# A change to a kernel

A Trainium2 kernel in raw Bass. Each change is traced through the code before it is run; then its result is given, and at the end why.

## The inputs

From the reference program:

~~~python
D_MODEL = 1024
BATCH = 1
SEQ = 1024
DEPTH = 2
DEC_BATCH = 1
DEC_SEQ = 64
PAST_LEN = 1024
CHUNK = 64
D_MIX = D_MODEL
A_WIDTH = D_MIX // 2
A_BLOCKS = 8
A_BLOCK_W = A_WIDTH // A_BLOCKS
CONV_W = 4
LRU_C = 8.0
B_HEAD_DIM = 64
B_WIDTH = D_MIX // 4
B_HEADS = B_WIDTH // B_HEAD_DIM
IDX_HEADS = 8
IDX_DIM = 32
TOPK_MAX = 256
C_HALF = 32
C_HEAD_DIM = 2 * C_HALF
C_WIDTH = D_MIX // 4
C_HEADS = C_WIDTH // C_HEAD_DIM
Q_BLOCK = 128
EPS = 1e-6
IN_SIZES = (A_WIDTH, A_WIDTH, B_WIDTH, B_WIDTH, B_WIDTH, B_WIDTH, IDX_HEADS * IDX_DIM, IDX_DIM, IDX_HEADS,
            C_WIDTH, C_WIDTH, C_WIDTH, C_WIDTH)
D_IN = sum(IN_SIZES)
kernel_name = 'hybrid_rglru_dsa_diffattn_stream_step'
~~~

The reference program's inputs, by name, type and shape:

~~~text
x_prompt: float32 [1, 1024, 1024]
x_sample: float32 [1, 64, 1024]
cache_a_conv: float32 [2, 1, 3, 512]
state_a_h: float32 [2, 1, 512]
cache_b_k: float32 [2, 1, 1024, 4, 64]
cache_b_v: float32 [2, 1, 1024, 4, 64]
cache_b_kidx: float32 [2, 1, 1024, 32]
cache_c_k: float32 [2, 1, 1024, 4, 64]
cache_c_v: float32 [2, 1, 1024, 4, 64]
norm_pre: float32 [2, 1024]
norm_post: float32 [2, 1024]
w_in: float32 [2, 1024, 3368]
w_out: float32 [2, 1024, 1024]
a_conv_w: float32 [2, 4, 512]
a_conv_b: float32 [2, 512]
a_rg_w: float32 [2, 8, 64, 64]
a_rg_b: float32 [2, 512]
a_in_w: float32 [2, 8, 64, 64]
a_in_b: float32 [2, 512]
a_lambda: float32 [2, 512]
c_lam_q1: float32 [2, 32]
c_lam_k1: float32 [2, 32]
c_lam_q2: float32 [2, 32]
c_lam_k2: float32 [2, 32]
c_subln: float32 [2, 64]
~~~

## The kernel

This version passes the check below. Parts that the changes do not touch are left out, as marked.

~~~python
import concourse.bass as bass
from concourse import mybir
from contextlib import ExitStack
DEPTH = 2
P = 128
DM = 1024
KT = DM // P
NPR, NSA = 1024, 64
N = NPR + NSA
NT = 9
SAMPLE = NT - 1
PAST = 1024
AW = 512
AJ = AW // P
TAPS = 4
AXW = (TAPS - 1) + NPR + (TAPS - 1) + NSA
ACW = AXW - (TAPS - 1)
AS0 = NPR + TAPS - 1
HB, DB = 4, 64
HC, DC = 4, 64
CHALF = 32
HI, DI = 8, 32
TOPK = 256
EPS = 1e-6
LRU_C = 8.0
BW = 256
UW = 256
BANK = 512
LOWEST = -3.4028234663852886e38
MASKED = -1e30
UNITS = ["iq", "ik", "ax0", "ax1", "ag0", "ag1", "ck", "cq", "bk", "bq", "bv", "bg", "cv", "cg"]
RING = 2
C_CONVW, C_CONVB, C_RB, C_IB, C_LAM, C_BUF, C_H0 = 0, 16, 20, 24, 28, 32, 44
C_GPRE, C_INIT, C_LAMV, C_SUB = 48, 56, 58, 58 + 4 * CHALF
C_N = C_SUB + DC
def rows(t):
    return P if t < SAMPLE else NSA
def width(t):
    return P * (t + 1) if t < SAMPLE else PAST + NSA
def pieces(w):
    return [(c, min(BANK, w - c)) for c in range(0, w, BANK)]
def even_pieces(w):
    n = -(-w // BANK)
    return [(w // n * i, BANK * i, w // n) for i in range(n)]
TOKENS = [(0, 384), (384, 384), (768, 320)]
FBANKS = 4
GATE = [(0, 364), (364, 364), (728, 363)]
TMG = [(0, 2), (2, 4), (4, 6), (6, 8), (8, 9)]
SCORED = [t for t in range(NT) if width(t) > TOPK]
SC0, _at = {}, 0
for _t in SCORED:
    SC0[_t] = _at
    _at += width(_t)
SCW = _at
IXW = SCW // 2 + N
ORDER = [2, SAMPLE, 3, 0, 1, 4, 5, 6, 7]
BITS = 31
SPLITS = [8, 8, BITS - 16]
FIRST_PROJ = 3
BACKLOG = 4
YTR = 2
def schedule():
    units = [(t, kind, h) for t in ORDER for kind in "CB" for h in range(4)]
    steps = []
    per = 8
    waiting = []
    finish = []
    def qk(i):
        return [("qk", i, m) for m in range(2 if units[i][1] == "C" else 1)]
    def some_proj():
        if not waiting:
            return []
        n, q = waiting.pop(0)
        return [("proj", n, q)] + ([("square", n)] if q == 3 else [])
    steps += qk(0)
    for i, (t, kind, h) in enumerate(units):
        nk = -(-width(t) // P)
        groups = [("tr", i, g) for g in range(-(-nk // 4))]
        nxt = qk(i + 1) if i + 1 < len(units) else []
        fill = []
        if i >= per * (ORDER.index(SAMPLE) + 1) + FIRST_PROJ and (kind == "C" or len(waiting) > BACKLOG):
            fill = some_proj()
        steps += nxt[:1]
        pv = [("pv", i - 1)] if i else []
        if len(groups) == 1:
            steps += pv
        if finish:
            steps.append(("rows", finish.pop(0)))
        steps += nxt[1:] + fill + groups[:1]
        if fill and fill[-1][0] == "square":
            finish.append(fill[-1][1])
        if len(groups) > 1:
            steps += pv
        steps += groups[1:]
        if i % per == YTR and i >= per:
            steps.append(("ytr", i // per - 1))
            waiting += [(i // per - 1, q) for q in range(4)]
    steps.append(("pv", len(units) - 1))
    steps += [("rows", n) for n in finish]
    while waiting:
        f = some_proj()
        steps += f + ([("rows", f[-1][1])] if len(f) > 1 else [])
    steps.append(("ytr", NT - 1))
    waiting += [(NT - 1, q) for q in range(4)]
    while waiting:
        f = some_proj()
        steps += f + ([("rows", f[-1][1])] if len(f) > 1 else [])
    return units, steps
def front():
    def mm(u, s, p):
        return [("mm", u, s, p, k) for k in range(KT)]
    steps = [("xt", 0), ("xt", 1), ("xt", 2)] + mm("iq", 0, 0) + [("xt", 3)] + mm("iq", 1, 0)
    steps += [("xt", 4), ("xt", 5)] + mm("iq", 0, 1) + [("xt", 6), ("xt", 7), ("xt", 8)] + mm("iq", 1, 1)
    steps += mm("iq", 0, 2) + mm("iq", 1, 2)
    for p in range(3):
        steps += mm("ik", 0, p)
    todo = [k for u in UNITS[2:6] for s in range(2) for p in range(3) for k in mm(u, s, p)]
    steps += todo[:KT]
    todo = todo[KT:]
    steps += [("iw",), ("iqs", SCORED[0], 0), ("iqs", SCORED[0], 1)]
    credit = 0.0
    for t in SCORED:
        w = min(width(t), PAST)
        for h in range(HI):
            steps.append(("ix", t, h))
            credit += 0.25 + w / 960 - w / 2400
            if h in (3, 5) and t != SCORED[-1]:
                steps.append(("iqs", SCORED[SCORED.index(t) + 1], h // 4))
            while credit > 0.64 and todo:
                steps.append(todo.pop(0))
                credit -= 0.64
    steps.append(("ixr",))
    steps += todo
    steps += [("ga", j, g, p) for j in range(AJ) for g in range(2) for p in range(3)]
    steps += [k for u in UNITS[6:10] for s in range(2) for p in range(3) for k in mm(u, s, p)]
    return steps + [("tm", u, g) for u in UNITS[10:] for g in range(len(TMG))]
ATT, STEPS = schedule()
FRONT = front()
MAPS = [s for s in STEPS if s[0] == "qk"]
SLOT = {k: n for n, k in enumerate(MAPS)}
RINGJOB = {k: n for n, k in enumerate([("fm",) + s[1:4] if s[0] == "mm" else s for s in FRONT
                                       if s[0] in ("ga", "tm") or (s[0] == "mm" and s[4] == 0)])}
XJOB = {k: n for n, k in enumerate([s for s in FRONT if s[0] in ("xt", "iw", "iqs", "ix", "ixr")])}
UNIT_END = {u: ("fm", u, 1, 2) for u in UNITS[:10]} | {u: ("tm", u, len(TMG) - 1) for u in UNITS[10:]}
UNIT_END["ik"] = ("fm", "ik", 0, 2)
TJOB = {k: n for n, k in enumerate([s for s in STEPS if s[0] in ("tr", "ytr")])}
def groups_of(i):
    return -(-(-(-width(ATT[i][0]) // P)) // 4)
def build(nc, x0, w_in, acst, gate_w, npost, w_out, ckT, kidxT, vcache,
          y, o_k, o_ik, o_v, o_conv, o_h):
    f32, bf16, i32, u16 = mybir.dt.float32, mybir.dt.bfloat16, mybir.dt.int32, mybir.dt.uint16
    ALU = mybir.AluOpType
    ACT = mybir.ActivationFunctionType
    X = mybir.AxisListType.X
    ctx = ExitStack()
    with ctx:
        f32r = mybir.dt.float32r
        room = [nc.sbuf_base]
        def region(name, cols):
            at = (room[0] + 31) // 32 * 32
            room[0] = at + 4 * cols
            return nc.alloc_sbuf_tensor_at(name, [P, cols], f32, offset=at), at
        def rounded(name, cols, at):
            return nc.alloc_sbuf_tensor_at(name, [P, cols], f32r, offset=at)
        def sb(name, cols, dt=f32):
            at = (room[0] + 31) // 32 * 32
            room[0] = at + cols * (2 if dt == bf16 else 4)
            return nc.alloc_sbuf_tensor_at(name, [P, cols], dt, offset=at)
# ... lines 169 to 187 left out
        sm = sb("sm", 256)
        smi = sb("smi", 32, i32)
# ... lines 190 to 202 left out
        tall = r_vg[:, AJ * ACW:2 * AJ * ACW]
        ax = [r_ax[:, j * AXW:(j + 1) * AXW] for j in range(AJ)]
# ... lines 205 to 218 left out
        unsel = {t: ixh[:, SC0[t]:SC0[t] + width(t)] for t in SCORED}
        eqs = ixh[:, SCW:SCW + N]
        eqn = r_ix[:, :].bitcast(u16)[:, SCW + N:SCW + 2 * N]
        sc = {t: r_sc[:, SC0[t]:SC0[t] + width(t)] for t in SCORED}
# ... lines 223 to 234 left out
        cnt, need = sm[:, 104:111], sm[:, 112:119]
        bitf = sm[:, 120:121]
# ... lines 237 to 245 left out
        sso, rso = sm[:, 176:178], sm[:, 178:180]
        hl = sm[:, 184:192].rearrange("p (j g) -> p j g", j=AJ)
        cvl = sm[:, 192:216].rearrange("p (j g c) -> p j g c", j=AJ, g=2)
        lamp = sm[:, 216:217]
        v, smask, cb, kb = smi[:, 0:7], smi[:, 7:14], smi[:, 14:21], smi[:, 21:28]
        bitv = smi[:, 28:29]
        lamjunk = sb("lamjunk", CHALF)
        sub2 = sb("sub2", DC)
        ps = ctx.enter_context(nc.psum_tensor("ps", [P, 8 * BANK], f32))
        slot_ap = [ps[:, 0:3 * BANK], ps[:, 3 * BANK:6 * BANK]]
        tbank = ps[:, 6 * BANK:7 * BANK]
        obank = ps[:, 7 * BANK:7 * BANK + DC]
        mixb = ps[:, 2 * BANK:4 * BANK].rearrange("p (s b) -> p s b", s=2)
        SEMS = []
        def sem(name):
            s = ctx.enter_context(nc.semaphore(name))
            SEMS.append(s)
            return s
# ... lines 264 to 279 left out
        conv_done, cvl_done = sem("conv_done"), sem("cvl_done")
        sp_e, sp_ready = sem("sp_e"), sem("sp_ready")
        dve_step, pool_step = sem("dve_step"), sem("pool_step")
# ... lines 283 to 285 left out
        qc_ready, qb_ready, qp_zero = sem("qc_ready"), sem("qb_ready"), sem("qp_zero")
        decay_done, gx_done = sem("decay_done"), sem("gx_done")
        m2_ready, root_ready = sem("m2_ready"), sem("root_ready")
        u_ready, h_ready, ya_ready = sem("u_ready"), sem("h_ready"), sem("ya_ready")
        hl_ready = sem("hl_ready")
        sel_ready = sem("sel_ready")
        lam_s, lam_e, lam_ready = sem("lam_s"), sem("lam_e"), sem("lam_ready")
        negm_ready, comb_ready = sem("negm_ready"), sem("comb_ready")
        yh_ready, y_ready = sem("yh_ready"), sem("y_ready")
        yT_ready = sem("yT_ready")
        sso_ready, rso_ready, res_ready = sem("sso_ready"), sem("rso_ready"), sem("res_ready")
        xres_in = sem("xres_in")
        kc_in, wo_in, gpost_in = sem("kc_in"), sem("wo_in"), sem("gpost_in")
        stored, y_stored, ik_stored = sem("stored"), sem("y_stored"), sem("ik_stored")
        setup = ctx.enter_context(nc.semaphore("setup"))
        with nc.Block() as block:
            @block.vector
            def _(dve):
# ... lines 304 to 307 left out
                fold = r_xn[:, P:P + DI]
                nc.vector.tensor_tensor(fold, idr[:, 0:DI], idr[:, DI:2 * DI], ALU.add).then_inc(setup, 1)
                dve.wait_ge(setup, 6)
                nc.vector.tensor_tensor(fold, fold, idr[:, 2 * DI:3 * DI], ALU.add).then_inc(setup, 1)
                dve.wait_ge(setup, 7)
                nc.vector.tensor_tensor(fold, fold, idr[:, 3 * DI:4 * DI], ALU.add).then_inc(setup, 1)
                dve.wait_ge(setup, 8)
                for n, m in enumerate((selh, sell)):
# ... lines 316 to 319 left out
            @block.gpsimd
            def _(pool):
                nc.gpsimd.memset(ident[:, :], 0.0).then_inc(setup, 1)
                nc.gpsimd.memset(diagm[:, :], 0.0).then_inc(setup, 1)
                nc.gpsimd.memset(mhalf[:, :], -0.5)
                nc.gpsimd.memset(chunk[:, :], 0.0).then_inc(setup, 1)
                pool.wait_ge(setup, 3)
                nc.gpsimd.memset(chunk[0:64, 64:128], 1.0)
                nc.gpsimd.affine_select(out=ident[:, :], in_=ident[:, :], compare_op=ALU.not_equal, fill=1.0,
                                        base=0, pattern=[[-1, P]], channel_multiplier=1).then_inc(setup, 1)
                nc.gpsimd.affine_select(out=diagm[:, :], in_=diagm[:, :], compare_op=ALU.not_equal, fill=MASKED,
                                        base=0, pattern=[[-1, P]], channel_multiplier=1)
        def on_slot(key, w=3 * BANK, r=P):
            slot = slot_ap[SLOT[key] % 2][0:r, :]
            if ATT[key[1]][0] != SAMPLE and SLOT[key] % 2:
                slot = slot[:, BANK:]
            return slot[:, 0:min(w, slot.shape[1])]
        def wait_filled(eng, key):
            n = SLOT[key]
            eng.wait_ge(filled[n % 2], n // 2 + 1)
        def wait_drained(eng, key):
            n = SLOT[key]
            eng.wait_ge(drained[n % 2], n // 2 + 1)
        def drains(ins, key):
            return ins.then_inc(drained[SLOT[key] % 2], 1)
        def on_ring(key, w=BANK, r=P):
            b = RINGJOB[key] % FBANKS
            return ps[0:r, BANK * b:BANK * b + w]
        def wait_ring_filled(eng, key):
            n = RINGJOB[key]
            eng.wait_ge(ring_filled[n % FBANKS], n // FBANKS + 1)
        def wait_ring_drained(eng, key):
            n = RINGJOB[key]
            eng.wait_ge(ring_drained[n % FBANKS], n // FBANKS + 1)
        def drains_ring(ins, key):
            return ins.then_inc(ring_drained[RINGJOB[key] % FBANKS], 1)
        def wait_unit(eng, u, s):
            for p in range(len(TOKENS)):
                wait_ring_drained(eng, ("fm", u, s, p))
        def on_x(key, w=2 * BANK, r=P):
            b = FBANKS + 2 * (XJOB[key] % 2)
            return ps[0:r, BANK * b:BANK * b + w]
        def wait_x_filled(eng, key):
            n = XJOB[key]
            eng.wait_ge(x_filled[n % 2], n // 2 + 1)
        def wait_x_drained(eng, key):
            n = XJOB[key]
            eng.wait_ge(x_drained[n % 2], n // 2 + 1)
        def drains_x(ins, key):
            return ins.then_inc(x_drained[XJOB[key] % 2], 1)
        def tokens_ready(eng):
            for key in list(RINGJOB)[-FBANKS:]:
                wait_ring_drained(eng, key)
        def sample_v(kt, kind, h):
            col = {"B": 0, "C": 2}[kind] * BW + DB * h
            if kt < PAST // P:
                return vc[:, kt, (0 if kind == "B" else BW) + DB * h:(0 if kind == "B" else BW) + DB * (h + 1)], P
            return vg[0:NSA, SAMPLE, col:col + DB], NSA
# ... lines 378 to 426 left out
        for layer in range(DEPTH):
            x_from = y if layer else x0
            with nc.Block() as block:
                @block.sync
                def _(sp):
                    def load_x(t):
                        r0 = P * t
                        sp.dma_start(xt[t][0:rows(t), :], x_from[r0:r0 + rows(t), :]).then_inc(x_in[t], 16)
                    def load_unit(u):
                        if u >= RING:
                            wait_ring_filled(sp, UNIT_END[UNITS[u - RING]])
                        sp.dma_start(ring[u % RING], w_in[layer, u]).then_inc(w_ready[u % RING], 16)
                    load_x(0)
# ... lines 440 to 455 left out
                    sp.wait_ge(ikf_ready, 1)
                    sp.dma_start(o_ik[layer], ikf[0:DI, :]).then_inc(ik_stored, 16)
                    for u in range(3, len(UNITS)):
                        load_unit(u)
                    wait_ring_filled(sp, UNIT_END[UNITS[-1]])
                    sp.dma_start(kTc, ckT[layer]).then_inc(kc_in, 16)
                    sp.dma_start(vc, vcache[layer]).then_inc(kc_in, 16)
                    sp.wait_ge(cvl_done, 1)
                    sp.dma_start(o_conv[layer], sm[:, 192:216]).then_inc(stored, 16)
                    sp.wait_ge(hl_ready, 1)
                    sp.dma_start(o_h[layer], sm[:, 184:192]).then_inc(stored, 16)
                    wait_unit(sp, "bk", 0)
                    wait_unit(sp, "bk", 1)
                    sp.dma_start(o_k[layer, :, 0:2, :], qk[:, 4:6, :]).then_inc(stored, 16)
                    sp.dma_start(o_k[layer, :, 2:4, :], qk[:, 0:2, :]).then_inc(stored, 16)
                    tokens_ready(sp)
                    for n, c in enumerate((0, 2)):
                        sp.dma_start(o_v[layer, n, 0:NPR].rearrange("(t p) n -> p t n", p=P),
                                     vg[:, 0:SAMPLE, c * BW:(c + 1) * BW]).then_inc(stored, 16)
                        sp.dma_start(o_v[layer, n, NPR:N], vg[0:NSA, SAMPLE, c * BW:(c + 1) * BW]).then_inc(stored, 16)
                    last = max(i for i, (t, _, _) in enumerate(ATT) if t == SAMPLE)
                    def finish(n):
                        t = ORDER[n]
                        r, r0 = rows(t), P * t
                        if n >= 1:
                            sp.wait_ge(res_ready, n)
                        sp.dma_start(xres[0:r, :], x_from[r0:r0 + r, :]).then_inc(xres_in, 16)
                    def store(n):
                        t = ORDER[n]
                        r, r0 = rows(t), P * t
                        sp.wait_ge(res_ready, n + 1)
                        sp.dma_start(y[r0:r0 + r, :], res[0:r, :]).then_inc(y_stored, 16)
# ... lines 488 to 495 left out
                    sp.wait_ge(stored, 16 * 8)
                    sp.wait_ge(ik_stored, 16)
                @block.gpsimd
                def _(pool):
                    steps = [0]
                    def link(ins):
                        steps[0] += 1
                        ins.then_inc(pool_step, 1)
                        pool.wait_ge(pool_step, steps[0])
                    nc.gpsimd.memset(r_res[:, :], 0.0).then_inc(wg_zero, 1)
                    for t in range(NT):
                        r = rows(t)
                        pool.wait_ge(ss_ready, t + 1)
                        link(nc.gpsimd.tensor_scalar(rsx[0:r, t:t + 1], ssx[0:r, t:t + 1], 1.0 / DM, EPS,
                                                     ALU.mult, ALU.add))
                        nc.gpsimd.tensor_tensor(rsx[0:r, t:t + 1], rsx[0:r, t:t + 1], mhalf[0:r, 0:1],
                                                ALU.pow).then_inc(rs_ready, 1)
                    pool.wait_ge(cst_in, 16)
                    link(nc.gpsimd.tensor_scalar(sub2[:, :], cst[:, C_SUB:C_SUB + DC],
                                                 cst[:, C_INIT + 1:C_INIT + 2], None, ALU.mult))
                    wait_unit(pool, "ax1", 0)
                    wait_unit(pool, "ax1", 1)
                    for j in range(AJ):
                        nc.gpsimd.tensor_copy(cvl[:, j, 0, :], ax[j][:, NPR:NPR + 3])
                        ins = nc.gpsimd.tensor_copy(cvl[:, j, 1, :], ax[j][:, AXW - 3:AXW])
                    ins.then_inc(cvl_done, 1)
                    for j in range(AJ):
                        wait_ring_drained(pool, ("ga", j, 1, 2))
                        nc.gpsimd.tensor_tensor(ac[j], ac[j], tw[2 * (j % 2) + 1], ALU.mult).then_inc(gx_done, 1)
                        q = ax[j][:, 0:ACW]
                        pool.wait_ge(tanh_ready, j + 1)
                        nc.gpsimd.tensor_scalar(q, q, 1.0, None, ALU.add).then_inc(ez1_ready, 1)
                        pool.wait_ge(ez1_ready, j + 1)
                        nc.gpsimd.tensor_tensor(q, q, tw[2 * (j % 2)], ALU.mult).then_inc(decay_done, 1)
                    pool.wait_ge(gx_done, AJ)
                    pool.wait_ge(root_ready, 1)
                    for j in range(AJ):
                        nc.gpsimd.tensor_tensor(ac[j], ac[j], tw[j], ALU.mult).then_inc(u_ready, 1)
                    for j in range(AJ):
                        pool.wait_ge(h_ready, 2 * j + 2)
                        if j == 0:
                            wait_unit(pool, "ag1", 0)
                            wait_unit(pool, "ag1", 1)
                        nc.gpsimd.tensor_tensor(ag[:, j, 0:NPR], ag[:, j, 0:NPR], tw[j][:, 0:NPR], ALU.mult)
                        nc.gpsimd.tensor_tensor(ag[:, j, NPR:N], ag[:, j, NPR:N], tw[j][:, AS0:ACW],
                                                ALU.mult).then_inc(ya_ready, 1)
                    pool.wait_ge(sel_ready, len(SCORED))
                    nc.gpsimd.memset(qpc, 0.0)
                    nc.gpsimd.memset(qpb, 0.0).then_inc(qp_zero, 1)
                    pool.wait_ge(qp_zero, 1)
                    for u in ("cq", "bq"):
                        wait_unit(pool, u, 0)
                        wait_unit(pool, u, 1)
                    def pad_c(n):
                        t, r = ORDER[n], rows(ORDER[n])
# ... lines 551 to 620 left out
                def _(act):
# ... lines 622 to 633 left out
                    def evac_fm(u, s, p):
                        key = ("fm", u, s, p)
                        wait_ring_filled(act, key)
                        c0, cn = TOKENS[p]
                        src = on_ring(key, cn)
                        if u == "iq":
                            nc.scalar.activation(iq3[0][:, s, c0:c0 + cn], src, ACT.Copy).then_inc(high_ready, 1)
                            return
                        if u == "ik":
                            ins = nc.scalar.activation(ikf[0:DI, c0:c0 + cn], src[0:DI, :], ACT.Copy)
                            if p == len(TOKENS) - 1:
                                ins.then_inc(ikf_ready, 1)
                            nc.scalar.activation(iwT[:, c0:c0 + cn], src[3 * DI:3 * DI + HI, :], ACT.Copy)
                            nc.scalar.activation(iks[0:3 * DI, c0:c0 + cn], src[0:3 * DI, :], ACT.Copy)\
                              .then_inc(high_ready, 1)
                            return
                        if u[:2] == "ax":
                            j = 2 * int(u[2]) + s
                            pn = min(cn, NPR - c0)
                            ins = nc.scalar.activation(ax[j][:, 3 + c0:3 + c0 + pn], src[:, 0:pn], ACT.Copy)
                            if pn < cn:
                                ins = nc.scalar.activation(ax[j][:, AXW - NSA:AXW], src[:, pn:cn], ACT.Copy)
                        elif u[:2] == "ag":
                            j = 2 * int(u[2]) + s
                            ins = nc.scalar.activation(ag[:, j, c0:c0 + cn], src, ACT.Silu)
                        else:
                            scale = {"cq": CHALF ** -0.5, "bq": DB ** -0.5}.get(u, 1.0)
                            ins = nc.scalar.activation(qk[:, QK0[u] + s, c0:c0 + cn], src, ACT.Copy, scale=scale)
                        drains_ring(ins, key)
                    def weights_out():
                        key = ("iw",)
                        wait_x_filled(act, key)
                        nc.scalar.activation(sm[:, 32:32 + SAMPLE * HI], on_x(key, SAMPLE * HI), ACT.Copy)
                        drains_x(nc.scalar.activation(sm[0:NSA, 32 + SAMPLE * HI:32 + NT * HI],
                                                      on_x(key, NT * HI)[0:NSA, SAMPLE * HI:NT * HI], ACT.Copy), key)
                    def stack_out(t, half):
                        key = ("iqs", t, half)
                        r = rows(t)
                        wait_x_filled(act, key)
                        if t in SCORED[2:] and half == 0:
                            wait_x_filled(act, ("ix", SCORED[SCORED.index(t) - 2], HI - 1))
                        src = on_x(key).rearrange("p (g n) -> p g n", g=2)[:, :, 0:2 * r]\
                            .rearrange("p g (c n) -> p g c n", c=2)
                        drains_x(nc.scalar.activation(iqs4[SCORED.index(t) % 2][:, 2 * half:2 * half + 2, :, 0:r], src,
                                                      ACT.Copy), key)
# ... lines 679 to 694 left out
                    def gate_out(j, g, p):
# ... lines 696 to 702 left out
                        drains_ring(nc.scalar.activation(tw[b + g][:, c0:c0 + cn], on_ring(key, cn), ACT.Sigmoid,
                                                         bias=bias), key)
                        if (g, p) != (1, len(GATE) - 1):
                            return
                        if j == 0:
                            act.wait_ge(sp_ready, 1)
                            act.wait_ge(cvl_done, 1)
                        for q in range(len(GATE)):
                            wait_ring_drained(act, ("ga", j, 0, q))
                        act.wait_ge(conv_done, j + 1)
                        nc.scalar.activation(ax[j][:, 0:ACW], tw[b], ACT.Exp, scale=nsp8[:, j:j + 1]).then_inc(ez_ready, 1)
                        act.wait_ge(ez_ready, j + 1)
                        nc.scalar.activation(tw[b], tw[b], ACT.Tanh, scale=sp4[:, j:j + 1]).then_inc(tanh_ready, 1)
                    def rows_out(u, g):
                        key = ("tm", u, g)
                        t0, t1 = TMG[g]
                        wait_ring_filled(act, key)
                        if u == UNITS[10] and g == 0:
                            act.wait_ge(ya_ready, AJ)
                            act.wait_ge(hl_ready, 1)
                        r = rows(t0)
                        c = VG0[u] * BW
                        src = on_ring(key, (t1 - t0) * BW, r).rearrange("p (t n) -> p t n", n=BW)
                        fn = ACT.Silu if u[1] == "g" else ACT.Copy
                        drains_ring(nc.scalar.activation(vg[0:r, t0:t1, c:c + BW], src, fn), key)
                    n = 0
                    for s in FRONT:
                        if s[0] == "mm" and s[4] == KT - 1:
                            evac_fm(s[1], s[2], s[3])
                            if s[1:4] == ("ck", 1, 0):
                                act.wait_ge(m2_ready, AJ)
                                nc.scalar.activation(tall, tall, ACT.Sqrt, scale=-1.0).then_inc(root_ready, 1)
                        elif s[0] == "iw":
                            weights_out()
                        elif s[0] == "iqs":
                            stack_out(s[1], s[2])
                        elif s[0] in ("ix", "ixr"):
                            relu_out(s, n)
# ... lines 741 to 743 left out
                        elif s[0] == "tm":
                            rows_out(s[1], s[2])
                    act.wait_ge(sel_ready, len(SCORED))
                    nmap = 0
                    for s in STEPS:
# ... lines 749 to 782 left out
                def _(dve):
                    steps = [0]
                    def link(ins):
                        steps[0] += 1
                        ins.then_inc(dve_step, 1)
                        dve.wait_ge(dve_step, steps[0])
# ... lines 789 to 798 left out
                    def scale_x(t):
                        r = rows(t)
                        dve.wait_ge(rs_ready, t + 1)
                        vec.tensor_scalar(xt[t][0:r, :], xt[t][0:r, :], rsx[0:r, t:t + 1], None,
                                          ALU.mult).then_inc(xs_ready, 1)
# ... lines 804 to 881 left out
                            ins = vec.scalar_tensor_tensor(new, src, iw[0:NSA, SAMPLE, h:h + 1], new, ALU.mult, ALU.add)
                        if h < HI - 1:
                            link(ins)
                    ins.then_inc(rl_used, 1)
                    n += 1
                    dve.wait_ge(rl_used, n)
                    for t in SCORED:
                        if t != SAMPLE:
                            vec.memset(sc[t][0:64, width(t) - 64:width(t)], LOWEST)
                    def count(bound, last_inc):
                        for c, t in enumerate(SCORED):
                            b = bound if isinstance(bound, float) else bound[0:rows(t), c:c + 1]
                            ins = vec.tensor_scalar(unsel[t][0:rows(t), :], sc[t][0:rows(t), :], b, None,
                                                    ALU.is_ge, ALU.add, accum_out=cnt[0:rows(t), c:c + 1])
                        return ins
                    dve.wait_ge(ik_stored, 16)
                    vec.memset(unsel[SAMPLE][NSA:P, :], 0.0)
                    link(vec.memset(bitf, float(2 ** 30)))
                    vec.tensor_copy(bitv, bitf)
                    vec.memset(v, 0)
                    link(count(0.0, None))
                    link(vec.tensor_scalar(smask, cnt, float(TOPK), -1.0, ALU.is_lt, ALU.mult))
                    def search(rounds):
                        base = steps[0]
                        per = 4
                        with dve.Fori(0, rounds) as i:
                            vec.scalar_tensor_tensor(cb, v, bitv, smask, ALU.bitwise_or, ALU.bitwise_xor)\
                               .then_inc(dve_step, 1)
                            dve.wait_ge(dve_step, i * per + (base + 1))
                            count(cb.bitcast(f32), None).then_inc(dve_step, 1)
                            dve.wait_ge(dve_step, i * per + (base + 2))
                            vec.tensor_scalar(kb, cnt, float(TOPK), bitf, ALU.is_ge, ALU.mult).then_inc(dve_step, 1)
                            dve.wait_ge(dve_step, i * per + (base + 3))
                            vec.tensor_tensor(v, v, kb, ALU.bitwise_or)
                            vec.tensor_scalar(bitv, bitf, 0.5, None, ALU.mult)
                            vec.tensor_scalar(bitf, bitf, 0.5, None, ALU.mult).then_inc(dve_step, 1)
                            dve.wait_ge(dve_step, i * per + (base + 4))
                        steps[0] = base + per * rounds
                    search(SPLITS[0])
                    dve.wait_ge(pads, 1)
                    for j in range(AJ):
                        wait_unit(dve, "ax%d" % (j // 2), j % 2)
                        wcol = [cst[:, C_CONVW + AJ * k + j:C_CONVW + AJ * k + j + 1] for k in range(TAPS)]
                        link(vec.tensor_scalar(ac[j], ax[j][:, 0:ACW], wcol[0], cst[:, C_CONVB + j:C_CONVB + j + 1],
                                               ALU.mult, ALU.add))
                        for k in range(1, TAPS):
                            ins = vec.scalar_tensor_tensor(ac[j], ax[j][:, k:k + ACW], wcol[k], ac[j], ALU.mult, ALU.add)
                            if k < TAPS - 1:
                                link(ins)
                        ins.then_inc(conv_done, 1)
                    search(SPLITS[1])
                    dve.wait_ge(decay_done, AJ)
                    dve.wait_ge(gx_done, AJ)
                    for j in range(AJ):
                        q = ax[j][:, 0:ACW]
                        vec.scalar_tensor_tensor(tw[j], q, -2.0, q, ALU.add, ALU.mult).then_inc(m2_ready, 1)
                    for j in range(AJ):
                        q = ax[j][:, 0:ACW]
                        ins = vec.tensor_scalar(q, q, -1.0, 1.0, ALU.mult, ALU.add)
                    link(ins)
                    for j in range(AJ):
                        a = ax[j][:, 0:ACW]
                        dve.wait_ge(u_ready, j + 1)
                        vec.tensor_tensor_scan(tw[j][:, 0:NPR], a[:, 0:NPR], ac[j][:, 0:NPR], 0.0, ALU.mult, ALU.add)\
                           .then_inc(h_ready, 1)
                        vec.tensor_tensor_scan(tw[j][:, AS0:ACW], a[:, AS0:ACW], ac[j][:, AS0:ACW],
                                               cst[:, C_H0 + j:C_H0 + j + 1], ALU.mult, ALU.add).then_inc(h_ready, 1)
                    dve.wait_ge(h_ready, 2 * AJ)
                    for j in range(AJ):
                        vec.tensor_copy(hl[:, j, 0:1], tw[j][:, NPR - 1:NPR])
                        ins = vec.tensor_copy(hl[:, j, 1:2], tw[j][:, ACW - 1:ACW])
                    ins.then_inc(hl_ready, 1)
                    search(SPLITS[2])
                    link(vec.tensor_tensor(cb, v, smask, ALU.bitwise_xor))
                    thr = cb.bitcast(f32)
                    for c, t in enumerate(SCORED):
                        r, w = rows(t), width(t)
                        ins = vec.tensor_scalar(unsel[t][0:r, :], sc[t][0:r, :], thr[0:r, c:c + 1], None,
                                                ALU.is_gt, ALU.add, accum_out=cnt[0:r, c:c + 1])
                    link(ins)
# ... lines 962 to 1013 left out
                    def wait_free(key):
                        n = SLOT[key]
                        if n >= 2:
                            pe.wait_ge(drained[n % 2], n // 2)
                    def fills(ins, key):
                        ins.then_inc(filled[SLOT[key] % 2], 1)
                    def wait_ring_free(key):
                        n = RINGJOB[key]
                        if n >= FBANKS:
                            pe.wait_ge(ring_drained[n % FBANKS], n // FBANKS)
                    def fills_ring(ins, key):
                        ins.then_inc(ring_filled[RINGJOB[key] % FBANKS], 1)
                    def wait_x_free(key):
                        n = XJOB[key]
                        if n >= 2:
                            pe.wait_ge(x_drained[n % 2], n // 2)
                    def fills_x(ins, key):
                        ins.then_inc(x_filled[XJOB[key] % 2], 1)
                    def transpose_x(t):
                        r = rows(t)
                        key = ("xt", t)
                        wait_x_free(key)
                        pe.wait_ge(xs_ready, t + 1)
                        for k in range(KT):
                            ins = nc.tensor.transpose(on_x(key)[:, P * k:P * k + r], xt[t][0:r, P * k:P * (k + 1)],
                                                      ident[0:r, 0:r])
                        fills_x(ins, key)
                    def unit_in(u):
                        n = UNITS.index(u)
                        pe.wait_ge(w_ready[n % RING], 16 * (n // RING + 1))
                        return ring[n % RING]
# ... lines 1045 to 1060 left out
                    def head_weights():
                        key = ("iw",)
                        for p in range(len(TOKENS)):
                            wait_ring_drained(pe, ("fm", "ik", 0, p))
                        wait_x_free(key)
                        for t in range(NT):
                            ins = nc.tensor.transpose(on_x(key)[0:rows(t), HI * t:HI * (t + 1)],
                                                      iwT[:, P * t:P * t + rows(t)], ident[0:HI, 0:HI])
                        fills_x(ins, key)
# ... lines 1070 to 1080 left out
                    def index(t, h):
                        key = ("ix", t, h)
                        if h == 0:
                            wait_x_drained(pe, ("iqs", t, 0))
                            wait_x_drained(pe, ("iqs", t, 1))
                        wait_x_free(key)
                        q = iqs4[SCORED.index(t) % 2][:, h % 4, h // 4, :]
                        keys = iks if t < SAMPLE else ikcs
                        for c0, b0, cn in even_pieces(min(width(t), PAST)):
                            ins = nc.tensor.matmul(on_x(key)[:, b0:b0 + cn], q, keys[:, c0:c0 + cn], start=True, stop=True)
                        fills_x(ins, key)
                    def index_rest():
                        key = ("ixr",)
                        wait_x_free(key)
                        for h in range(HI):
                            q = iqs4[SCORED.index(SAMPLE) % 2][:, h % 4, h // 4, :]
                            ins = nc.tensor.matmul(on_x(key)[:, NSA * h:NSA * (h + 1)], q, iks[:, NPR:N],
                                                   start=True, stop=True)
                        fills_x(ins, key)
                    def gates(j, g, p):
                        key = ("ga", j, g, p)
                        c0, cn = GATE[p]
                        if (j, g, p) == (0, 0, 0):
                            pe.wait_ge(wg_in, 32)
                        if (g, p) == (0, 0):
                            pe.wait_ge(conv_done, j + 1)
                        wait_ring_free(key)
                        fills_ring(nc.tensor.matmul(on_ring(key, cn), wg[:, j, g, :], ac[j][:, c0:c0 + cn],
                                                    start=True, stop=True), key)
# ... lines 1110 to 1251 left out
def kernel(x_prompt, x_sample, cache_a_conv, state_a_h, cache_b_k, cache_b_v, cache_b_kidx, cache_c_k, cache_c_v,
# ... lines 1253 to 1258 left out
    L = DEPTH
# ... lines 1260 to 1267 left out
    def cols(name):
        a, n = col[name]
        return w[..., a:a + n]
# ... lines 1271 to 1278 left out
    def channels(a, n):
        return np.asarray(a).reshape(L, n, AJ, P).transpose(0, 3, 1, 2)
# ... lines 1281 to 1292 left out
    def heads_first(a):
        return np.asarray(a).reshape(L, PAST, 2, P).transpose(0, 3, 2, 1)
# ... lines 1295 to 1310 left out
    args = [nc.dram_tensor(n, a.shape, mybir.dt.float32, kind="ExternalInput").ap() for n, a in arrays.items()]
    args += [nc.dram_tensor(n, s, mybir.dt.float32, kind="ExternalOutput").ap() for n, s in outs.items()]
# ... lines 1313 to 1321 left out
    def group(g):
        s = slice(0, NPR) if g == 0 else slice(NPR, N)
        return [c(o_conv[g]), c(o_h[g]), c(o_k[0][:, None, s]), c(o_v[0][:, None, s]), c(o_ik[:, None, s]),
                c(o_k[1][:, None, s]), c(o_v[1][:, None, s])]
    return tuple([c(y[None, 0:NPR]), c(y[None, NPR:N])] + group(0) + group(1))
~~~

## The check

Each version is built for the chip and then run in the instruction-level simulator with its race detector on. The run must end, and the outputs must be finite and agree with the reference within bounds. A version can fail by a data race, a semaphore race, a deadlock, NaN or inf, wrong values, a read of memory that it has not written, or a refusal by the build. The simulator fills memory that was never written with NaN and refuses most reads of bytes that still belong to an earlier tile. The race detector takes semaphore waits and drains, with what follows from them, as order. Queue order serves between TensorE's matmuls and transposes, except in the row-tile case below; on another engine it does not order a compute instruction's write after an earlier compute instruction's read, whatever the distance. It also counts as data races, when nothing orders them, two engines on one PSUM bank and 32-partition quadrant, reads included; two matmuls from different row tiles of one tiling mode into one bank and quadrant; and two Pool instructions in which different Q7 cores both read or both write the same 16 partitions, the cores being counted from each operand's start partition. A wait on an engine's compute instruction covers its earlier compute instructions. Most reads of SBUF or PSUM bytes last written under another tensor's name are refused, padding included.

## Change 1, to the kernel above

~~~diff
--- before.py
+++ after.py
@@ -28,7 +28,7 @@
 BANK = 512
 LOWEST = -3.4028234663852886e38
 MASKED = -1e30
-UNITS = ["iq", "ik", "ax0", "ax1", "ag0", "ag1", "ck", "cq", "bk", "bq", "bv", "bg", "cv", "cg"]
+UNITS = ["iq", "ik", "ax0", "ax1", "ck", "cq", "ag0", "ag1", "bk", "bq", "bv", "bg", "cv", "cg"]
 RING = 2
 C_CONVW, C_CONVB, C_RB, C_IB, C_LAM, C_BUF, C_H0 = 0, 16, 20, 24, 28, 32, 44
 C_GPRE, C_INIT, C_LAMV, C_SUB = 48, 56, 58, 58 + 4 * CHALF
@@ -46,6 +46,8 @@
 FBANKS = 4
 GATE = [(0, 364), (364, 364), (728, 363)]
 TMG = [(0, 2), (2, 4), (4, 6), (6, 8), (8, 9)]
+GATES_AT = [3, 5, 7, 9]
+ROOT_AT = 15
 SCORED = [t for t in range(NT) if width(t) > TOPK]
 SC0, _at = {}, 0
 for _t in SCORED:
@@ -53,9 +55,14 @@
     _at += width(_t)
 SCW = _at
 IXW = SCW // 2 + N
+COUNTS_AT = [6, 8, 10] + list(range(11, 11 + 28))
 ORDER = [2, SAMPLE, 3, 0, 1, 4, 5, 6, 7]
 BITS = 31
-SPLITS = [8, 8, BITS - 16]
+SPLITS = [5, 3, BITS - 8]
+ACT_TILES = [6, 7, SAMPLE]
+DVE_TILES = [t for t in SCORED if t not in ACT_TILES]
+ND = len(DVE_TILES)
+NS = len(SCORED)
 FIRST_PROJ = 3
 BACKLOG = 4
 YTR = 2
@@ -114,6 +121,16 @@
     steps += mm("iq", 0, 2) + mm("iq", 1, 2)
     for p in range(3):
         steps += mm("ik", 0, p)
+    def after_piece(done):
+        new = []
+        if done in GATES_AT:
+            j = GATES_AT.index(done)
+            new += [("ga", j, g, p) for g in range(2) for p in range(3)]
+        if done in COUNTS_AT:
+            new.append(("count", COUNTS_AT.index(done)))
+        if done == ROOT_AT:
+            new.append(("root",))
+        return new
     todo = [k for u in UNITS[2:6] for s in range(2) for p in range(3) for k in mm(u, s, p)]
     steps += todo[:KT]
     todo = todo[KT:]
@@ -130,10 +147,20 @@
                 steps.append(todo.pop(0))
                 credit -= 0.64
     steps.append(("ixr",))
-    steps += todo
-    steps += [("ga", j, g, p) for j in range(AJ) for g in range(2) for p in range(3)]
-    steps += [k for u in UNITS[6:10] for s in range(2) for p in range(3) for k in mm(u, s, p)]
-    return steps + [("tm", u, g) for u in UNITS[10:] for g in range(len(TMG))]
+    todo += [k for u in UNITS[6:10] for s in range(2) for p in range(3) for k in mm(u, s, p)]
+    done = 0
+    for k in todo:
+        steps.append(k)
+        if k[4] < KT - 1:
+            continue
+        done += 1
+        steps += after_piece(done)
+    for u in UNITS[10:]:
+        for g in range(len(TMG)):
+            steps.append(("tm", u, g))
+            done += 1
+            steps += after_piece(done)
+    return steps
 ATT, STEPS = schedule()
 FRONT = front()
 MAPS = [s for s in STEPS if s[0] == "qk"]
@@ -249,6 +276,9 @@
         lamp = sm[:, 216:217]
         v, smask, cb, kb = smi[:, 0:7], smi[:, 7:14], smi[:, 14:21], smi[:, 21:28]
         bitv = smi[:, 28:29]
+        limit, kbf, maskf = sm[:, 224:227], sm[:, 228:231], sm[:, 232:235]
+        sti = sb("sti", 16, i32)
+        maski = smi[:, 29:32]
         lamjunk = sb("lamjunk", CHALF)
         sub2 = sb("sub2", DC)
         ps = ctx.enter_context(nc.psum_tensor("ps", [P, 8 * BANK], f32))
@@ -289,6 +319,7 @@
         u_ready, h_ready, ya_ready = sem("u_ready"), sem("h_ready"), sem("ya_ready")
         hl_ready = sem("hl_ready")
         sel_ready = sem("sel_ready")
+        cand_ready, act_counted = sem("cand_ready"), sem("act_counted")
         lam_s, lam_e, lam_ready = sem("lam_s"), sem("lam_e"), sem("lam_ready")
         negm_ready, comb_ready = sem("negm_ready"), sem("comb_ready")
         yh_ready, y_ready = sem("yh_ready"), sem("y_ready")
@@ -460,7 +491,7 @@
                     wait_ring_filled(sp, UNIT_END[UNITS[-1]])
                     sp.dma_start(kTc, ckT[layer]).then_inc(kc_in, 16)
                     sp.dma_start(vc, vcache[layer]).then_inc(kc_in, 16)
-                    sp.wait_ge(cvl_done, 1)
+                    sp.wait_ge(cvl_done, AJ)
                     sp.dma_start(o_conv[layer], sm[:, 192:216]).then_inc(stored, 16)
                     sp.wait_ge(hl_ready, 1)
                     sp.dma_start(o_h[layer], sm[:, 184:192]).then_inc(stored, 16)
@@ -513,12 +544,10 @@
                     pool.wait_ge(cst_in, 16)
                     link(nc.gpsimd.tensor_scalar(sub2[:, :], cst[:, C_SUB:C_SUB + DC],
                                                  cst[:, C_INIT + 1:C_INIT + 2], None, ALU.mult))
-                    wait_unit(pool, "ax1", 0)
-                    wait_unit(pool, "ax1", 1)
                     for j in range(AJ):
+                        wait_unit(pool, "ax%d" % (j // 2), j % 2)
                         nc.gpsimd.tensor_copy(cvl[:, j, 0, :], ax[j][:, NPR:NPR + 3])
-                        ins = nc.gpsimd.tensor_copy(cvl[:, j, 1, :], ax[j][:, AXW - 3:AXW])
-                    ins.then_inc(cvl_done, 1)
+                        nc.gpsimd.tensor_copy(cvl[:, j, 1, :], ax[j][:, AXW - 3:AXW]).then_inc(cvl_done, 1)
                     for j in range(AJ):
                         wait_ring_drained(pool, ("ga", j, 1, 2))
                         nc.gpsimd.tensor_tensor(ac[j], ac[j], tw[2 * (j % 2) + 1], ALU.mult).then_inc(gx_done, 1)
@@ -706,13 +735,20 @@
                             return
                         if j == 0:
                             act.wait_ge(sp_ready, 1)
-                            act.wait_ge(cvl_done, 1)
                         for q in range(len(GATE)):
                             wait_ring_drained(act, ("ga", j, 0, q))
                         act.wait_ge(conv_done, j + 1)
+                        act.wait_ge(cvl_done, j + 1)
                         nc.scalar.activation(ax[j][:, 0:ACW], tw[b], ACT.Exp, scale=nsp8[:, j:j + 1]).then_inc(ez_ready, 1)
                         act.wait_ge(ez_ready, j + 1)
                         nc.scalar.activation(tw[b], tw[b], ACT.Tanh, scale=sp4[:, j:j + 1]).then_inc(tanh_ready, 1)
+                    def count_out(n):
+                        act.wait_ge(cand_ready, n + 1)
+                        for t in ACT_TILES:
+                            c, r = SCORED.index(t), rows(t)
+                            nc.scalar.activation(unsel[t][0:r, :], sc[t][0:r, :], ACT.Sign, scale=-1.0,
+                                                 bias=cb.bitcast(f32)[0:r, c:c + 1],
+                                                 accum_out=cnt[0:r, c:c + 1]).then_inc(act_counted, 1)
                     def rows_out(u, g):
                         key = ("tm", u, g)
                         t0, t1 = TMG[g]
@@ -729,9 +765,11 @@
                     for s in FRONT:
                         if s[0] == "mm" and s[4] == KT - 1:
                             evac_fm(s[1], s[2], s[3])
-                            if s[1:4] == ("ck", 1, 0):
-                                act.wait_ge(m2_ready, AJ)
-                                nc.scalar.activation(tall, tall, ACT.Sqrt, scale=-1.0).then_inc(root_ready, 1)
+                        elif s[0] == "root":
+                            act.wait_ge(m2_ready, AJ)
+                            nc.scalar.activation(tall, tall, ACT.Sqrt, scale=-1.0).then_inc(root_ready, 1)
+                        elif s[0] == "count":
+                            count_out(s[1])
                         elif s[0] == "iw":
                             weights_out()
                         elif s[0] == "iqs":
@@ -885,39 +923,6 @@
                     ins.then_inc(rl_used, 1)
                     n += 1
                     dve.wait_ge(rl_used, n)
-                    for t in SCORED:
-                        if t != SAMPLE:
-                            vec.memset(sc[t][0:64, width(t) - 64:width(t)], LOWEST)
-                    def count(bound, last_inc):
-                        for c, t in enumerate(SCORED):
-                            b = bound if isinstance(bound, float) else bound[0:rows(t), c:c + 1]
-                            ins = vec.tensor_scalar(unsel[t][0:rows(t), :], sc[t][0:rows(t), :], b, None,
-                                                    ALU.is_ge, ALU.add, accum_out=cnt[0:rows(t), c:c + 1])
-                        return ins
-                    dve.wait_ge(ik_stored, 16)
-                    vec.memset(unsel[SAMPLE][NSA:P, :], 0.0)
-                    link(vec.memset(bitf, float(2 ** 30)))
-                    vec.tensor_copy(bitv, bitf)
-                    vec.memset(v, 0)
-                    link(count(0.0, None))
-                    link(vec.tensor_scalar(smask, cnt, float(TOPK), -1.0, ALU.is_lt, ALU.mult))
-                    def search(rounds):
-                        base = steps[0]
-                        per = 4
-                        with dve.Fori(0, rounds) as i:
-                            vec.scalar_tensor_tensor(cb, v, bitv, smask, ALU.bitwise_or, ALU.bitwise_xor)\
-                               .then_inc(dve_step, 1)
-                            dve.wait_ge(dve_step, i * per + (base + 1))
-                            count(cb.bitcast(f32), None).then_inc(dve_step, 1)
-                            dve.wait_ge(dve_step, i * per + (base + 2))
-                            vec.tensor_scalar(kb, cnt, float(TOPK), bitf, ALU.is_ge, ALU.mult).then_inc(dve_step, 1)
-                            dve.wait_ge(dve_step, i * per + (base + 3))
-                            vec.tensor_tensor(v, v, kb, ALU.bitwise_or)
-                            vec.tensor_scalar(bitv, bitf, 0.5, None, ALU.mult)
-                            vec.tensor_scalar(bitf, bitf, 0.5, None, ALU.mult).then_inc(dve_step, 1)
-                            dve.wait_ge(dve_step, i * per + (base + 4))
-                        steps[0] = base + per * rounds
-                    search(SPLITS[0])
                     dve.wait_ge(pads, 1)
                     for j in range(AJ):
                         wait_unit(dve, "ax%d" % (j // 2), j % 2)
@@ -929,7 +934,72 @@
                             if k < TAPS - 1:
                                 link(ins)
                         ins.then_inc(conv_done, 1)
-                    search(SPLITS[1])
+                    for t in SCORED:
+                        if t != SAMPLE:
+                            vec.memset(sc[t][0:64, width(t) - 64:width(t)], LOWEST)
+                    def count(bound, tiles):
+                        for t in tiles:
+                            c = SCORED.index(t)
+                            b = bound if isinstance(bound, float) else bound[0:rows(t), c:c + 1]
+                            ins = vec.tensor_scalar(unsel[t][0:rows(t), :], sc[t][0:rows(t), :], b, None,
+                                                    ALU.is_ge, ALU.add, accum_out=cnt[0:rows(t), c:c + 1])
+                        return ins
+                    dve.wait_ge(ik_stored, 16)
+                    vec.memset(unsel[SAMPLE][NSA:P, :], 0.0)
+                    link(vec.memset(bitf, float(2 ** 30)))
+                    vec.tensor_copy(bitv, bitf)
+                    vec.memset(v, 0)
+                    for t in ACT_TILES:
+                        c = SCORED.index(t)
+                        vec.memset(limit[:, c - ND:c - ND + 1], float(width(t) - 2 * TOPK))
+                    vec.memset(maskf[:, 0:1], 65535.0)
+                    vec.memset(maskf[:, 1:2], 2147418112.0)
+                    link(vec.memset(maskf[:, 2:3], 65536.0))
+                    link(vec.tensor_copy(maski, maskf))
+                    link(count(0.0, SCORED))
+                    link(vec.tensor_scalar(smask, cnt, float(TOPK), -1.0, ALU.is_lt, ALU.mult))
+                    rounds_done = [0]
+                    def search(rounds):
+                        base, first = steps[0], rounds_done[0]
+                        per = 4
+                        with dve.Fori(0, rounds) as i:
+                            vec.scalar_tensor_tensor(cb, v, bitv, smask, ALU.bitwise_or, ALU.bitwise_xor)\
+                               .then_inc(cand_ready, 1)
+                            dve.wait_ge(cand_ready, i + (first + 1))
+                            count(cb.bitcast(f32), DVE_TILES).then_inc(dve_step, 1)
+                            dve.wait_ge(dve_step, i * per + (base + 1))
+                            vec.tensor_scalar(kb[:, 0:ND], cnt[:, 0:ND], float(TOPK), bitf, ALU.is_ge, ALU.mult)
+                            dve.wait_ge(act_counted, i * len(ACT_TILES) + len(ACT_TILES) * (first + 1))
+                            vec.tensor_tensor(kbf, cnt[:, ND:NS], limit, ALU.is_le).then_inc(dve_step, 1)
+                            dve.wait_ge(dve_step, i * per + (base + 2))
+                            vec.tensor_scalar(kb[:, ND:NS], kbf, bitf, None, ALU.mult).then_inc(dve_step, 1)
+                            dve.wait_ge(dve_step, i * per + (base + 3))
+                            vec.tensor_tensor(v, v, kb, ALU.bitwise_or)
+                            vec.tensor_scalar(bitv, bitf, 0.5, None, ALU.mult)
+                            vec.tensor_scalar(bitf, bitf, 0.5, None, ALU.mult).then_inc(dve_step, 1)
+                            dve.wait_ge(dve_step, i * per + (base + 4))
+                        steps[0] = base + per * rounds
+                        rounds_done[0] = first + rounds
+                    def settle():
+                        va, sa = v[:, ND:NS], smask[:, ND:NS]
+                        low, high, one, two, ca = (sti[:, 3 * q:3 * q + 3] for q in range(5))
+                        m16, mhi, carry = (maski[:, q:q + 1].to_broadcast([P, 3]) for q in range(3))
+                        link(vec.tensor_tensor(low, va, m16, ALU.bitwise_and))
+                        link(vec.tensor_scalar(low, low, 1.0, None, ALU.add))
+                        link(vec.tensor_tensor(one, low, carry, ALU.bitwise_and))
+                        link(vec.tensor_tensor(low, low, m16, ALU.bitwise_and))
+                        link(vec.tensor_tensor(high, va, mhi, ALU.bitwise_and))
+                        link(vec.tensor_tensor(high, high, one, ALU.add))
+                        link(vec.tensor_tensor(two, high, low, ALU.bitwise_or))
+                        link(vec.tensor_tensor(cb[:, ND:NS], two, sa, ALU.bitwise_xor))
+                        link(count(cb.bitcast(f32), ACT_TILES))
+                        link(vec.tensor_scalar(ca, cnt[:, ND:NS], float(TOPK), -1.0, ALU.is_ge, ALU.mult))
+                        link(vec.tensor_tensor(two, two, va, ALU.bitwise_xor))
+                        link(vec.tensor_tensor(two, two, ca, ALU.bitwise_and))
+                        link(vec.tensor_tensor(va, va, two, ALU.bitwise_xor))
+                        link(vec.tensor_scalar(ca, va, 8388608.0, -1.0, ALU.is_ge, ALU.mult))
+                        link(vec.tensor_tensor(va, va, ca, ALU.bitwise_and))
+                    search(SPLITS[0])
                     dve.wait_ge(decay_done, AJ)
                     dve.wait_ge(gx_done, AJ)
                     for j in range(AJ):
@@ -939,6 +1009,7 @@
                         q = ax[j][:, 0:ACW]
                         ins = vec.tensor_scalar(q, q, -1.0, 1.0, ALU.mult, ALU.add)
                     link(ins)
+                    search(SPLITS[1])
                     for j in range(AJ):
                         a = ax[j][:, 0:ACW]
                         dve.wait_ge(u_ready, j + 1)
@@ -952,6 +1023,7 @@
                         ins = vec.tensor_copy(hl[:, j, 1:2], tw[j][:, ACW - 1:ACW])
                     ins.then_inc(hl_ready, 1)
                     search(SPLITS[2])
+                    settle()
                     link(vec.tensor_tensor(cb, v, smask, ALU.bitwise_xor))
                     thr = cb.bitcast(f32)
                     for c, t in enumerate(SCORED):
~~~

### Trace

1. The hunks in order.
- `UNITS`: `ck`, `cq` move ahead of `ag0`, `ag1`.
- Constants: `GATES_AT`, `ROOT_AT`, `COUNTS_AT`, `SPLITS=[5,3,23]`. `ACT_TILES=[6,7,8]`, `DVE_TILES=[2,3,4,5]`, ND=4, NS=7.
- `front()`: gates, counts and the root are interleaved with unit pieces; this touches `RINGJOB` and banks 0-3.
- New buffers: `limit`, `kbf`, `maskf` (sm 224-234), `sti` (15 of 16 columns used), `maski` (smi 29-31).
- New semaphores `cand_ready`, `act_counted`. `cvl_done` now reaches 4.
- ACT gains `count_out`, and Sqrt moves to a `root` step.
- DVE: convolution comes before the search, the count is split, and `settle` is new.

2. How many pieces remain after indexing? The capped widths sum to 384+512+640+768+896+1024+1024=5248. Credit is 56*0.25 + 8*5248*0.000625 = 40.24, so about 62 matmuls are popped. With the first 8, that makes 70 of 192: eight whole pieces and six matmuls. So `done` 1..16 finishes ax1 (by 4), ck (5-10) and cq (11-16). Then ag takes 17-28, bk and bq 29-40, and tm 41-60. `COUNTS_AT` has 3+28=31 entries, 6 to 38, and SPLITS sums to 31. Every count is emitted exactly once.

3. Does `RINGJOB` still match evacuation order? A gate is appended only after `k[4] == KT - 1`, so no unit piece is open across it. The job number taken at k=0 equals the ACT order. `root` and `count` are no ring jobs. The last four jobs are still tm steps, as `tokens_ready` assumes.

4. Gate deadlock? Gate 0 is at done 3, the eleventh piece, while ax1's last piece is the twelfth. PE waits `conv_done` 1, which needs only ax0 s=0 (pieces 1-3). Gates 1, 2 and 3 come at 5, 7 and 9, after piece 12. ACT waits `cvl_done` j+1. Pool now releases copy 0 after its own `wait_unit`, so gate 0 does not need ax1. With the old single increment it would have been circular; the per-j increment closes it.

5. Count deadlock? Count 0 at done 6 needs `cand_ready` 1. DVE gets there after conv 3, whose pieces ACT drained by done 4. `search(5)` consumes counts at 6, 8, 10, 11, 12. DVE then waits `decay_done` 4, and ACT issued tanh 3 at done 9. m2 follows, and `search(3)` takes counts 5, 6, 7 at done 13, 14, 15. At 15 `after_piece` puts the count before root, so ACT serves round 7 and then runs Sqrt. `m2_ready` 4 came before that search. The scans need `u_ready`, supplied by Pool after root. The last 23 rounds use 16..38. At 41 ACT waits `ya_ready` and `hl_ready`; ag1 is finished at 28 and the scans are past. No cycle.

6. The loop's semaphore values. Round 0: `cand_ready` 1, DVE count to `dve_step` base+1, `act_counted` 3, kbf base+2, kb base+3, bitf base+4. Round 4: cand 5, act 15. Second search with first=5: cand 6, act 3*6=18. Round 30: cand 31, act 93. `per = 4` matches the four `dve_step` increments.

7. Does ACT race on cb, cnt or unsel? ACT reads cb after `cand_ready`. DVE rewrites cb only in the next round, after `act_counted`. ACT's writes of cnt[4:7] are read after that same wait, and ACT's next write needs the next `cand_ready`, issued after the kbf wait. ACT's rewrite of unsel follows through the same chain. The first ACT write follows `link(count(0.0, SCORED))`. DVE touches cnt[0:4] and other unsel columns meanwhile. `settle` starts after the last `act_counted` wait.

8. Same-engine gaps on DVE: kb[:,0:4] has no increment of its own, but the later kbf increment covers it before v reads kb. The maskf memsets are linked before `maski`. Every `settle` step is linked. The memsets of sc follow `rl_used` and precede the linked bitf. bitv and bitf keep their old text.

9. Is the convolution too early, now before `ik_stored`? It writes ac and reads ax. ikf's placement is in left-out lines. The wait still stands before the first unsel write. No printed line puts ikf under ac.

10. ck is written earlier; could qk cover index data? ACT's gate 0 at done 3 waits `conv_done`, hence DVE is past `rl_used`, before ck is evacuated at 5. The placement itself is left out.

11. Exp overwrites ax[j]. Its other readers are conv j and the cvl copy; `conv_done` j+1 and `cvl_done` j+1 close both. SP stores cvl after `cvl_done` 4. gate_out's wait for tw reuse is partly left out.

12. The Sign arithmetic: the sum is L-G = 2L+E-W, tested `is_le` against W-512. Above the true threshold, L ≥ W-255, so the sum is at least W-510 and fails. One step below it with E=0, L ≤ W-256 and it passes. At the threshold a tie may fail. So the search ends on v* or v*-1, and `settle` tries v+1 with an exact count. Limits are 384, 512 and 576.

13. Is `settle` exact in fp32? The low half plus 1 is at most 65536. High plus carry is a multiple of 65536 with at most 16 bits. The masks 65535, 0x7FFF0000 and 65536 are exact in fp32. The flush below 8388608 turns subnormal thresholds into 0, which changes nothing unless scores are subnormal. On negative thresholds v is large, so the flush does not act.

14. Rows 64-127 of the SAMPLE column: the count writes only 0:64. If stale cnt is 0, `is_le` sets every bit and v+1 gives 2^31 in int32. Those rows never serve as a bound, since `bound[0:rows(t)]` cuts them. The initialisation of cnt is left out; the old code already read the whole of cnt.

15. Operands: ACT's bias is an fp32 [P,1] view in SBUF, with an accumulator output. unsel's dtype is left out; the sign values there are overwritten by the final `is_gt`. The Trainium skill, in "ScalarE activation tables: per-element evaluation and per-set limits", says the accumulator adds fp32 results, so counts do not depend on unsel. Root writes `tall` after `m2_ready` 4.

16. PE's walk of FRONT is left out, so how it skips `root` and `count` is not seen. Growth is about 64 bytes per partition.

17. Weighing: no printed line gives a race, a cycle or wrong arithmetic. The riskiest new access is ACT writing cnt and unsel inside the DVE loop, closed by `dve.wait_ge(act_counted, ...)` and `act.wait_ge(cand_ready, n + 1)`. What remains is hidden aliasing and the unused sample rows. The forecast is a pass.

Verdict before the run: it passes the check (chance of passing: 77 in 100).

### Result

The version passed the check. It also gave the right result on a Trainium2 chip.

## Why change 1 passed

A near version deadlocked:

~~~text
DeadlockException: Deadlock detected!
simulate(): machine quiescent with 45 timeline(s) still parked — deadlock:
  core 0 I-159: parked on SemWait { wait: SyncWait { sync_type: semaphore, id: 102, ant_name: Some("ring_filled2"), wait_mode: sem_ge_imm, wait_value: Some(13), wait_reg: None }, receive_overhead_ns: 0 }
  core 0 I-2139: parked on SemWait { wait: SyncWait { sync_type: semaphore, id: 106, ant_name: Some("ring_drained2"), wait_mode: sem_ge_imm, wait_value: Some(7), wait_reg: None }, receive_overhead_ns: 7 }
[cut]
~~~

From that version to this one:

~~~diff
--- before.py
+++ after.py
@@ -492,5 +492,5 @@
                     sp.dma_start(kTc, ckT[layer]).then_inc(kc_in, 16)
                     sp.dma_start(vc, vcache[layer]).then_inc(kc_in, 16)
-                    sp.wait_ge(cvl_done, 1)
+                    sp.wait_ge(cvl_done, AJ)
                     sp.dma_start(o_conv[layer], sm[:, 192:216]).then_inc(stored, 16)
                     sp.wait_ge(hl_ready, 1)
@@ -545,10 +545,8 @@
                     link(nc.gpsimd.tensor_scalar(sub2[:, :], cst[:, C_SUB:C_SUB + DC],
                                                  cst[:, C_INIT + 1:C_INIT + 2], None, ALU.mult))
-                    wait_unit(pool, "ax1", 0)
-                    wait_unit(pool, "ax1", 1)
                     for j in range(AJ):
+                        wait_unit(pool, "ax%d" % (j // 2), j % 2)
                         nc.gpsimd.tensor_copy(cvl[:, j, 0, :], ax[j][:, NPR:NPR + 3])
-                        ins = nc.gpsimd.tensor_copy(cvl[:, j, 1, :], ax[j][:, AXW - 3:AXW])
-                    ins.then_inc(cvl_done, 1)
+                        nc.gpsimd.tensor_copy(cvl[:, j, 1, :], ax[j][:, AXW - 3:AXW]).then_inc(cvl_done, 1)
                     for j in range(AJ):
                         wait_ring_drained(pool, ("ga", j, 1, 2))
@@ -738,8 +736,8 @@
                         if j == 0:
                             act.wait_ge(sp_ready, 1)
-                            act.wait_ge(cvl_done, 1)
                         for q in range(len(GATE)):
                             wait_ring_drained(act, ("ga", j, 0, q))
                         act.wait_ge(conv_done, j + 1)
+                        act.wait_ge(cvl_done, j + 1)
                         nc.scalar.activation(ax[j][:, 0:ACW], tw[b], ACT.Exp, scale=nsp8[:, j:j + 1]).then_inc(ez_ready, 1)
                         act.wait_ge(ez_ready, j + 1)
~~~

The fragile place is the first gate group, moved to `GATES_AT[0]` = 3. Seventy of the 192 unit matmuls are issued before `("ixr",)`, so done 3 is the eleventh ax piece. Piece twelve, `("fm","ax1",1,2)`, comes after the gates. Jobs 0-8 are iq and ik, 9-19 the eleven pieces, 20-25 gate 0, and 26 piece twelve.

In the near version ACT waits `cvl_done` inside gate 0's last `gate_out`, before it evacuates job 26. Pool raised `cvl_done` only after `wait_unit(pool, "ax1", 1)`, which needs job 26 drained. That is a cycle.

The message fits: 26 % 4 = 2 and 26 // 4 + 1 = 7, the parked `ring_drained2` >= 7. The message does not name the engine of I-2139: Pool and DVE's convolution 3 wait for this job, and so does PE, whose `wait_ring_free` for job 30 (30 % 4 = 2, 30 // 4 = 7) asks for the same value. `ring_filled2` >= 13 is job 50, `("fm","ck",1,2)`, likely SP before loading ag0. ACT's own wait is in the cut part.

In this version `wait_unit(pool, "ax%d" % (j // 2), j % 2)` with an increment per j, and `act.wait_ge(cvl_done, j + 1)`, let gate 0 pass on ax0's first half. Exp still cannot overwrite `ax[j]` before its copy. The original kernel kept `cvl_done` 1 safe by issuing all gates after `steps += todo`.

The rule comes from the code: ACT's program order plus the semaphore waits.

The trace in hindsight. The forecast was right. Step 4 decided it: it placed gate 0 at the eleventh piece and said "With the old single increment it would have been circular", which is the near version's deadlock.

The 62 popped matmuls, the piece positions, 31 counts, the semaphore values 18, 31 and 93, the limits 384, 512 and 576, and the 64 bytes all hold.

Steps 9, 10, 11, 14, 15 and 16 leaned in part on left-out lines: buffer placement, `tw` reuse, the initialisation of `cnt`, the dtype of `unsel`, and PE's walk of `FRONT`. The pass settles these for the simulator. The correct chip result is separate evidence for the values on that run.

To carry over. When work is moved earlier in an engine's static order, list each wait inside it and check that no producer needs a later evacuation by that same engine. A single completion increment over a whole loop may then need to become one per item, with the final reader waiting for all.
